# Head-0 PE ordering around the ada column sum, and an earlier start of weight rounding in the first FFN pair

A Trainium2 kernel in raw Bass, reviewed for correctness before it was run.

## The reference

~~~python
import jax, jax.numpy as jnp
from jax import lax
import numpy as np
D_MODEL = 2048
BATCH = 1
SEQ = 512
DEPTH = 1
GRID_W = 64
CTX_LEN = 256
D_MIX = D_MODEL
D_FOURIER = D_MIX // 2
N_FOURIER_GROUPS = 4
FOURIER_GROUP = D_FOURIER // N_FOURIER_GROUPS
D_LRU = D_MIX - D_FOURIER
N_LRU_HEADS = 8
LRU_HEAD = D_LRU // N_LRU_HEADS
LRU_CONV = 4
LRU_C = 8.0
D_FF = 5632
FFN_CONV = 3
N_MOD = 6
EPS = 1e-6
POS_BASE = 10000.0
kernel_name = "hybrid_fourier_rglru_dit_block"
def rms_norm(x, g):
    xf = x.astype(jnp.float32)
    y = xf * lax.rsqrt(jnp.mean(xf * xf, axis=-1, keepdims=True) + EPS)
    return (y * g.astype(jnp.float32)).astype(x.dtype)
def depthwise_conv(x, w, b, left):
    k_w = w.shape[0]
    n = x.shape[1]
    xp = jnp.pad(x, ((0, 0), (left, k_w - 1 - left), (0, 0)))
    y = b
    for k in range(k_w):
        y = y + xp[:, k:k + n] * w[k]
    return y
def grid_pos_embed(n_tokens, dtype):
    rows = n_tokens // GRID_W
    row = jnp.repeat(jnp.arange(rows, dtype=jnp.float32), GRID_W)
    col = jnp.tile(jnp.arange(GRID_W, dtype=jnp.float32), rows)
    quarter = D_MODEL // 4
    freqs = POS_BASE ** (-jnp.arange(quarter, dtype=jnp.float32) / quarter)
    def enc(p):
        ang = p[:, None] * freqs[None, :]
        return jnp.concatenate([jnp.sin(ang), jnp.cos(ang)], axis=-1)
    return jnp.concatenate([enc(row), enc(col)], axis=-1).astype(dtype)
def modulation(cond, w_ada, b_ada):
    m = jax.nn.silu(cond) @ w_ada + b_ada
    return [t[:, None, :] for t in jnp.split(m, N_MOD, axis=-1)]
def modulate(h, shift, scale):
    return h * (1 + scale) + shift
def mixer_inputs(h, w_in, conv_w, conv_b):
    proj = h @ w_in
    u_f, u_x, u_g = jnp.split(proj, [D_FOURIER, D_FOURIER + D_LRU], axis=-1)
    x_c = depthwise_conv(u_x, conv_w, conv_b, LRU_CONV // 2)
    return u_f, x_c, u_g
def lru_coeffs(x_c, w_a, b_a, w_x, b_x, lam):
    bsz, n, _ = x_c.shape
    xh = x_c.reshape(bsz, n, N_LRU_HEADS, LRU_HEAD)
    r = jax.nn.sigmoid((jnp.einsum('blhi,hij->blhj', xh, w_a).reshape(bsz, n, D_LRU) + b_a).astype(jnp.float32))
    i = jax.nn.sigmoid((jnp.einsum('blhi,hij->blhj', xh, w_x).reshape(bsz, n, D_LRU) + b_x).astype(jnp.float32))
    log_a = LRU_C * r * jax.nn.log_sigmoid(lam.astype(jnp.float32))
    a = jnp.exp(log_a)
    inp = jnp.sqrt(-jnp.expm1(2.0 * log_a)) * i * x_c.astype(jnp.float32)
    return a, inp
def linear_scan(a, b, h0, reverse):
    if h0 is not None:
        if reverse:
            b = b.at[:, -1].add(a[:, -1] * h0)
        else:
            b = b.at[:, 0].add(a[:, 0] * h0)
    def combine(e1, e2):
        a1, b1 = e1
        a2, b2 = e2
        return a1 * a2, a2 * b1 + b2
    _, h = lax.associative_scan(combine, (a, b), reverse=reverse, axis=1)
    return h
def bi_rglru(x_c, w_a, b_a, w_x, b_x, lam, h0_fwd, h0_bwd):
    a_f, i_f = lru_coeffs(x_c, w_a[0], b_a[0], w_x[0], b_x[0], lam[0])
    h_f = linear_scan(a_f, i_f, h0_fwd, reverse=False)
    a_b, i_b = lru_coeffs(x_c, w_a[1], b_a[1], w_x[1], b_x[1], lam[1])
    h_b = linear_scan(a_b, i_b, h0_bwd, reverse=True)
    return h_f, h_b
def fourier_mix(u_f, w_f, b_f):
    bsz, n, _ = u_f.shape
    ug = u_f.reshape(bsz, n, N_FOURIER_GROUPS, FOURIER_GROUP).astype(jnp.float32)
    f = jnp.fft.fft2(ug, axes=(1, 3), norm="ortho").real.astype(u_f.dtype)
    y = jnp.einsum('blgc,gcd->blgd', f, w_f).reshape(bsz, n, D_FOURIER)
    return y + b_f
def mixer_output(u_f, h_f, h_b, u_g, w_f, b_f, w_out):
    y_fourier = fourier_mix(u_f, w_f, b_f)
    y_lru = (h_f + h_b).astype(u_g.dtype) * jax.nn.gelu(u_g, approximate=True)
    return jnp.concatenate([y_fourier, y_lru], axis=-1) @ w_out
def conv_ffn(h, w_up, conv_w, conv_b, w_down):
    up = depthwise_conv(h @ w_up, conv_w, conv_b, FFN_CONV // 2)
    g, v = jnp.split(up, 2, axis=-1)
    return (jax.nn.gelu(g, approximate=True) * v) @ w_down
def setup_inputs(seed: int = 0) -> dict:
    key = jax.random.key(seed)
    ks = jax.random.split(key, 32)
    f32 = jnp.float32
    nrm = lambda k, shape, s: jax.random.normal(k, shape, f32) * s
    u = jax.random.uniform(ks[16], (DEPTH, 2, D_LRU), f32, 0.9, 0.999)
    a_base = u ** (1.0 / LRU_C)
    lam = jnp.log(a_base) - jnp.log1p(-a_base)
    return {
        "x": nrm(ks[0], (BATCH, SEQ, D_MODEL), 1.0),
        "c": nrm(ks[1], (BATCH, D_MODEL), 1.0),
        "ctx": nrm(ks[2], (BATCH, CTX_LEN, D_MODEL), 1.0),
        "c_ctx": nrm(ks[3], (D_MODEL,), 1.0),
        "w_ada": nrm(ks[4], (DEPTH, D_MODEL, N_MOD * D_MODEL), 0.5 * D_MODEL ** -0.5),
        "b_ada": nrm(ks[5], (DEPTH, N_MOD * D_MODEL), 0.01),
        "g_mix_pre": 1.0 + nrm(ks[6], (DEPTH, D_MODEL), 0.02),
        "g_mix_post": 1.0 + nrm(ks[7], (DEPTH, D_MODEL), 0.02),
        "g_ffn_pre": 1.0 + nrm(ks[8], (DEPTH, D_MODEL), 0.02),
        "g_ffn_post": 1.0 + nrm(ks[9], (DEPTH, D_MODEL), 0.02),
        "w_in": nrm(ks[10], (DEPTH, D_MODEL, D_FOURIER + 2 * D_LRU), D_MODEL ** -0.5),
        "conv_lru_w": nrm(ks[11], (DEPTH, LRU_CONV, D_LRU), LRU_CONV ** -0.5),
        "conv_lru_b": nrm(ks[12], (DEPTH, D_LRU), 0.01),
        "w_rec_gate": nrm(ks[13], (DEPTH, 2, N_LRU_HEADS, LRU_HEAD, LRU_HEAD), LRU_HEAD ** -0.5),
        "b_rec_gate": nrm(ks[14], (DEPTH, 2, D_LRU), 0.01),
        "w_in_gate": nrm(ks[15], (DEPTH, 2, N_LRU_HEADS, LRU_HEAD, LRU_HEAD), LRU_HEAD ** -0.5),
        "b_in_gate": nrm(ks[17], (DEPTH, 2, D_LRU), 0.01),
        "lru_lambda": lam,
        "w_fourier": nrm(ks[18], (DEPTH, N_FOURIER_GROUPS, FOURIER_GROUP, FOURIER_GROUP), FOURIER_GROUP ** -0.5),
        "b_fourier": nrm(ks[19], (DEPTH, D_FOURIER), 0.01),
        "w_out": nrm(ks[20], (DEPTH, D_MIX, D_MODEL), D_MIX ** -0.5),
        "w_up": nrm(ks[21], (DEPTH, D_MODEL, 2 * D_FF), D_MODEL ** -0.5),
        "conv_ffn_w": nrm(ks[22], (DEPTH, FFN_CONV, 2 * D_FF), FFN_CONV ** -0.5),
        "conv_ffn_b": nrm(ks[23], (DEPTH, 2 * D_FF), 0.01),
        "w_down": nrm(ks[24], (DEPTH, D_FF, D_MODEL), D_FF ** -0.5),
    }
def reference(x, c, ctx, c_ctx, w_ada, b_ada, g_mix_pre, g_mix_post, g_ffn_pre, g_ffn_post,
              w_in, conv_lru_w, conv_lru_b, w_rec_gate, b_rec_gate, w_in_gate, b_in_gate,
              lru_lambda, w_fourier, b_fourier, w_out, w_up, conv_ffn_w, conv_ffn_b, w_down):
    n_lat = x.shape[1]
    x = x + grid_pos_embed(n_lat, x.dtype)[None]
    for l in range(DEPTH):
        last = l == DEPTH - 1
        sh1, sc1, gt1, sh2, sc2, gt2 = modulation(c, w_ada[l], b_ada[l])
        csh1, csc1, cgt1, csh2, csc2, cgt2 = modulation(c_ctx[None], w_ada[l], b_ada[l])
        lru_p = (w_rec_gate[l], b_rec_gate[l], w_in_gate[l], b_in_gate[l], lru_lambda[l])
        hc = modulate(rms_norm(ctx, g_mix_pre[l]), csh1, csc1)
        uf_c, xc_c, ug_c = mixer_inputs(hc, w_in[l], conv_lru_w[l], conv_lru_b[l])
        hf_c, hb_c = bi_rglru(xc_c, *lru_p, None, None)
        hx = modulate(rms_norm(x, g_mix_pre[l]), sh1, sc1)
        uf_x, xc_x, ug_x = mixer_inputs(hx, w_in[l], conv_lru_w[l], conv_lru_b[l])
        hf_x, hb_x = bi_rglru(xc_x, *lru_p, hf_c[:, -1], hb_c[:, 0])
        y_x = mixer_output(uf_x, hf_x, hb_x, ug_x, w_fourier[l], b_fourier[l], w_out[l])
        x = x + gt1 * rms_norm(y_x, g_mix_post[l])
        hx2 = modulate(rms_norm(x, g_ffn_pre[l]), sh2, sc2)
        x = x + gt2 * rms_norm(conv_ffn(hx2, w_up[l], conv_ffn_w[l], conv_ffn_b[l], w_down[l]), g_ffn_post[l])
        if not last:
            y_c = mixer_output(uf_c, hf_c, hb_c, ug_c, w_fourier[l], b_fourier[l], w_out[l])
            ctx = ctx + cgt1 * rms_norm(y_c, g_mix_post[l])
            hc2 = modulate(rms_norm(ctx, g_ffn_pre[l]), csh2, csc2)
            ctx = ctx + cgt2 * rms_norm(conv_ffn(hc2, w_up[l], conv_ffn_w[l], conv_ffn_b[l], w_down[l]), g_ffn_post[l])
    return x
_drawn_inputs = setup_inputs
def setup_inputs(seed=0):
    import zlib
    import numpy as np
    out = dict(_drawn_inputs(seed))
    spreads = {}
    factors = {'ctx': 5.817,
     'b_ada': 4.136,
     'g_mix_pre': 7.998,
     'g_mix_post': 8.0,
     'g_ffn_pre': 24.392,
     'g_ffn_post': 31.977,
     'conv_lru_b': 8.0,
     'b_rec_gate': 64.0,
     'b_in_gate': 64.0,
     'b_fourier': 64.0,
     'conv_ffn_b': 49.079}
    for name, (base, spread) in spreads.items():
        noise = np.random.default_rng([zlib.crc32(name.encode()), seed]).standard_normal(out[name].shape)
        drawn = base * np.exp(spread * noise) if base else spread * noise
        out[name] = __import__('jax').numpy.asarray(drawn.astype(out[name].dtype))
    for name, factor in factors.items():
        out[name] = (out[name] * factor).astype(out[name].dtype)
    return out
~~~

## The kernel before

This version passed the check below.

Parts that the change does not touch are left out, as marked.

~~~python
from contextlib import ExitStack, contextmanager
import numpy as np
import concourse.bass as bass
from concourse import mybir
F32 = mybir.dt.float32
F32R = mybir.dt.float32r
ALU = mybir.AluOpType
ACT = mybir.ActivationFunctionType
ds = bass.ds
P = 128
D = 2048
KT = D // P
L = 512
C = 256
GRID = 64
HEADS = 8
GROUPS = 4
GW = 256
FT = 5632 // P
CH = 4
NCH = FT // CH
RING = 4
UNIT = 8 * P
NFREQ = L // 2 + 2
EPS = 1e-6
U_HEADS = 4 * HEADS
U_FOUR = 4 * GROUPS
U_OUT = 2 * KT
U_FFN = 2 * 2 * FT + NCH * KT // 2
UNITS = U_HEADS + U_FOUR + U_OUT + U_FFN
NADA = 4
ASLOTS = 4
ACOL = 256
NBG = (6 * D - NADA * 1024) // ACOL
BGU = KT // 2
FFN_ADA = NBG - 2
PAR = {}
NPAR = 0
# ... lines 39 to 43 left out
LATE = {}
NPOS = NLATE = 0
for _name, _n in (("row_pos", 8 * (L // GRID)), ("col_pos", 8 * GRID), ("ffn_conv_w", 3 * 2 * FT), ("ffn_conv_b", 2 * FT)):
    LATE[_name] = (NLATE, _n)
    NLATE += _n
    if _name == "col_pos":
        NPOS = NLATE
class Chain:
# ... lines 52 to 59 left out
    def loop(self, start, stop, per):
        first = self.base + self.k
        with self.eng.Fori(start, stop) as i:
            self.base, self.k = (i - start) * per + first, 0
            yield i
            assert self.k == per, (self.k, per)
        self.base, self.k = first + (stop - start) * per, 0
def build(nc, x_t, ctx_t, par_d, late_d, stream, ada0, adabg, gates_d, tabs_d, out_t):
    ctx = ExitStack()
    with ctx:
        def sem(name):
            return ctx.enter_context(nc.semaphore(name))
        def sbuf(stack, name, shape, dt=F32, side=None):
            return stack.enter_context(nc.sbuf_tensor(name, shape, dt, side=side))
# ... lines 74 to 86 left out
        def pcol(name, a=0, n=None):
            at, width = PAR[name]
            return par[:, ds(at + a, width if n is None else n)]
        def lcol(t, name, a=0, n=None):
            at, width = LATE[name]
            return t[:, ds(at + a, width if n is None else n)]
        def tile(t, k, a=0, b=L):
            return t[:, ds(k * L + a, b - a)]
# ... lines 95 to 155 left out
            act_lo = sbuf(s, "act_lo", [P, CH, L], F32R)
        fin.close()
        bank = [ctx.enter_context(nc.psum_tensor(f"bank{i}", [P, 512], F32)) for i in range(8)]
        par_in, pos_in, late_in = sem("par_in"), sem("pos_in"), sem("late_in")
        x_in, c_in = [sem(f"x_in{i}") for i in range(4)], sem("c_in")
        raw_in = [sem(f"raw_in{i}") for i in range(RING)]
        hi_done, lo_done = sem("hi_done"), sem("lo_done")
        ada0_used = sem("ada0_used")
        ada_in = [sem(f"ada_in{i}") for i in range(ASLOTS)]
        rows_copied, turned, mod_made = sem("rows_copied"), sem("turned"), sem("mod_made")
        ada_eaten, ada_summed, ada_read = sem("ada_eaten"), sem("ada_summed"), sem("ada_read")
        act_chain, dve_chain = sem("act_chain"), sem("dve_chain")
        csig_done, csil_done, exp_lam, decay_done = sem("csig_done"), sem("csil_done"), sem("exp_lam"), sem("decay_done")
        x_posed, sq_done, sq_added = sem("x_posed"), sem("sq_done"), sem("sq_added")
        totals, std_done, rms_done = sem("totals"), sem("std_done"), sem("rms_done")
        h_pre, h_rounded, h_ready = sem("h_pre"), sem("h_rounded"), sem("h_ready")
        ux_done, ug_done, gates_done = sem("ux_done"), sem("ug_done"), sem("gates_done")
        xc_seed, xc_done, xc_round, xc_split = sem("xc_seed"), sem("xc_done"), sem("xc_round"), sem("xc_split")
        gate_in, gate_hi, gate_lo = sem("gate_in"), sem("gate_hi"), sem("gate_lo")
        gelu_done, gates_read, exp_done, gap_done, root_done, scan_done, head_done = (
            sem(n) for n in ("gelu_done", "gates_read", "exp_done", "gap_done", "root_done", "scan_done", "head_done"))
        tab_in, tab_hi, tab_lo = sem("tab_in"), sem("tab_hi"), sem("tab_lo")
        uf_done, uf_copied, eo_done, eo_rounded, eo_split = (
            sem(n) for n in ("uf_done", "uf_copied", "eo_done", "eo_rounded", "eo_split"))
        m_done, m_rounded, m_split = sem("m_done"), sem("m_rounded"), sem("m_split")
        nyq_done, nyq_read = sem("nyq_done"), sem("nyq_read")
        p_done, p_rounded, p_split = sem("p_done"), sem("p_rounded"), sem("p_split")
        yf_done, yf_read = sem("yf_done"), sem("yf_read")
        yc_rounded, yc_ready = sem("yc_rounded"), sem("yc_ready")
        y_done, y_copied = sem("y_done"), sem("y_copied")
        y_normed, x1_done, x1_squared, x1_summed = (
            sem("y_normed"), (sem("x1_dve"), sem("x1_pool")), sem("x1_squared"), sem("x1_summed"))
        h2_pre, h2_rounded, h2_ready = ((sem(n + "_dve"), sem(n + "_pool")) for n in ("h2_pre", "h2_rounded", "h2_ready"))
        up_g, up_v, seed_g, seed_v = sem("up_g"), sem("up_v"), sem("seed_g"), sem("seed_v")
        conv_g, conv_v, ffn_gelu, ffn_prod = sem("conv_g"), sem("conv_v"), sem("ffn_gelu"), sem("ffn_prod")
        ffn_round, ffn_split = sem("ffn_round"), sem("ffn_split")
        down_done, down_added = sem("down_done"), sem("down_added")
        f_normed, out_ready, stored = sem("f_normed"), (sem("out_dve"), sem("out_pool")), sem("stored")
        def positions(x, tables, k, n):
            piece = x[:, k:k + n, :].rearrange("p k (r c) -> p k r c", c=GRID)
            if k < KT // 2:
                rows = L // GRID
                pos = lcol(tables, "row_pos", rows * k, rows * n).rearrange("p (k r o) -> p k r o", k=n, o=1)
            else:
                pos = lcol(tables, "col_pos", GRID * (k - KT // 2), GRID * n).rearrange("p (k o c) -> p k o c", k=n, o=1)
            return piece, piece, pos.broadcast_to([P, n, L // GRID, GRID])
        block = ctx.enter_context(nc.Block())
        GATE_BANKS = ((3, 5), (6, 1))
        POOL_SUM = [k for k in range(KT) if k % 3 != 2]
        POOL_H2 = [k for k in range(KT) if k % 3 == 2]
        def shared(sems, pool_tiles, k):
            mine = k in pool_tiles
            return sems[mine], sum((j in pool_tiles) == mine for j in range(k + 1))
        R_FOUR = U_HEADS // RING
        R_OUT = R_FOUR + U_FOUR // RING
        R_FFN = R_OUT + U_OUT // RING
        ROUNDS = UNITS // RING
        ADA_ROUNDS = NADA * KT // RING
        @block.sync
        def _(sp):
            def load_unit(rnd, s):
                if isinstance(rnd, int) and rnd == 0:
                    sp.wait_ge(ada0_used, NADA * KT - RING + s + 1)
                else:
                    sp.wait_ge(lo_done, rnd * RING + s - 3)
                sp.dma_start(w_raw[:, s, :], stream[rnd * RING + s]).then_inc(raw_in[s], 16)
            def load_ada(chunk, q):
                if not (isinstance(chunk, int) and chunk == 0 and q < ASLOTS):
                    sp.wait_ge(ada_eaten, chunk * BGU + q - ASLOTS + 1)
                sp.dma_start(ada_raw[:, q % ASLOTS, :], adabg[chunk * BGU + q]).then_inc(ada_in[q % ASLOTS], 16)
            def load_ada0(r):
                for s in range(RING):
                    if not isinstance(r, int) or r > 0:
                        sp.wait_ge(ada0_used, r * RING + s - 3)
                    sp.dma_start(w_raw[:, s, :], ada0[r * RING + s]).then_inc(raw_in[s], 16)
# ... lines 231 to 243 left out
            def head_loads(h):
                if not isinstance(h, int):
                    sp.wait_ge(gate_lo, h)
                sp.dma_start(g_raw[:, :], gates_d[h]).then_inc(gate_in, 16)
                if isinstance(h, int):
                    for q in range(BGU):
                        load_ada(0, q)
# ... lines 251 to 264 left out
            def four_loads(g):
                if not isinstance(g, int):
                    sp.wait_ge(tab_lo, g + 5)
                    sp.dma_start(wf_raw[:, :], tabs_d[g + 5, :, 0:2 * GW]).then_inc(tab_in, 16)
# ... lines 269 to 335 left out
        def _(act):
            chain = Chain(act, act_chain)
            sq_n = [0]
            def round_unit(rnd, s):
                act.wait_ge(raw_in[s], rnd * 16 + 16 * (ADA_ROUNDS + 1))
                nc.scalar.activation(w_hi[:, s, :], w_raw[:, s, :], ACT.Copy).then_inc(hi_done, 1)
            def square(dst, src, n):
                if not (isinstance(n, int) and n < 2):
                    act.wait_ge(sq_added, n - 1)
                nc.scalar.activation(dst, src, ACT.Square).then_inc(sq_done, 1)
# ... lines 346 to 370 left out
            for c in range(NADA):
                if c == NADA - 1:
                    round_unit(0, 0)
                if c > 0:
                    copy_rows(c, 1)
                if 0 < c < NADA - 1:
                    copy_rows(c + 1, 0)
                if c == NADA - 1:
                    round_unit(0, 1)
                for k in range(4 * c, 4 * c + 4):
                    act.wait_ge(h_pre, 2 * k + 1)
# ... lines 382 to 384 left out
                    nc.scalar.activation(hc_hi[:, k, :], c0[:, k, :], ACT.Identity,
                                         bias=mod_c[:, k:k + 1]).then_inc(h_rounded, 1)
            round_unit(0, 2)
            round_unit(0, 3)
            def head(h):
                first = isinstance(h, int)
                act.wait_ge(gate_in, h * 16 + 16)
                if not first:
                    act.wait_ge(gates_done, h * 2)
                nc.scalar.activation(g_hi[:, :], g_raw[:, :], ACT.Copy).then_inc(gate_hi, 1)
# ... lines 395 to 398 left out
                nc.scalar.activation(xc[:, 0:C], bank[2][:, 0:C], ACT.Identity, bias=bias, scale=taps).then_inc(xc_seed, 1)
                round_unit(h + 1, 0)
                round_unit(h + 1, 1)
                act.wait_ge(xc_done, h + 1)
                nc.scalar.activation(xc_hi[:, :], xc[:, :], ACT.Copy).then_inc(xc_round, 1)
# ... lines 404 to 406 left out
                for d in range(2):
                    act.wait_ge(gates_done, h * 2 + d + 1)
                    if not first:
                        act.wait_ge(scan_done, h * 2 + d - 1)
                    br, bi = pcol("gate_b", h * 4 + 2 * d, 1), pcol("gate_b", h * 4 + 2 * d + 1, 1)
# ... lines 412 to 416 left out
                chain.wait()
                if not first:
                    act.wait_ge(head_done, h)
                for d in range(2):
                    chain.step(nc.scalar.activation(lru_u[:, d, :], lru_r[:, d, :], ACT.Tanh,
                                                    scale=decay[:, 1, ds(h * 2 + d, 1)]))
                for d in range(2):
                    nc.scalar.activation(lru_r[:, d, :], lru_r[:, d, :], ACT.Exp,
                                         scale=decay[:, 2, ds(h * 2 + d, 1)]).then_inc(exp_done, 1)
                round_unit(h + 1, 2)
                round_unit(h + 1, 3)
                for d in range(2):
                    act.wait_ge(gap_done, h * 2 + d + 1)
# ... lines 430 to 433 left out
            def round_table(n, dst, src):
                act.wait_ge(tab_in, 80 if isinstance(n, int) else n * 16 + 16)
                nc.scalar.activation(dst, src[:, 0:dst.shape[-1]], ACT.Copy).then_inc(tab_hi, 1)
            def fourier_input(g, t):
                n = g * 2 + t
                act.wait_ge(uf_done, n + 1)
                round_unit(g + R_FOUR + 1, 2 * t)
                round_unit(g + R_FOUR + 1, 2 * t + 1)
                if isinstance(g, int) and t == 0:
                    act.wait_ge(head_done, HEADS)
                else:
                    act.wait_ge(eo_split, n)
                nc.scalar.activation(u_sb[:, :], bank[t][:, :], ACT.Copy).then_inc(uf_copied, 1)
                act.wait_ge(eo_done, n + 1)
                if not (isinstance(g, int) and g == 0):
                    act.wait_ge(p_done, g)
                nc.scalar.activation(nyq[:, t, 0:1], u_sb[:, C:C + 1], ACT.Copy)
# ... lines 451 to 489 left out
            with act.Fori(0, KT // 2 - 1) as i:
                for t in range(2):
                    out_tile(i, t)
                    round_unit(i + R_OUT + 1, 2 * t)
                    round_unit(i + R_OUT + 1, 2 * t + 1)
            out_tile(KT // 2 - 1, 0)
            round_unit(R_FFN, 0)
            round_unit(R_FFN, 1)
            out_tile(KT // 2 - 1, 1)
            std(2, bank[6], ss1[:, :])
            act.wait_ge(sq_added, 3 * KT)
            for k in range(KT):
                act.wait_ge(*shared(x1_done, POOL_SUM, k))
                if k > 1:
                    act.wait_ge(x1_summed, k - 1)
                nc.scalar.activation(sq1[:, k % 2, :], x1[:, k, :], ACT.Square).then_inc(x1_squared, 1)
                if k in (5, 9):
                    round_unit(R_FFN, 2 + k // 8)
            std(3, bank[5], ss1[:, :])
            act.wait_ge(late_in, 16)
            for k in range(KT):
                shift = mod_x[:, 3 * KT + k:3 * KT + k + 1]
                act.wait_ge(*shared(h2_pre, POOL_H2, k))
                if k in POOL_H2:
                    chain.step(nc.scalar.activation(tile(acc, k), tile(acc, k), ACT.Identity,
                                                    bias=shift, scale=gain_f[:, k:k + 1]))
                    chain.wait()
                    nc.scalar.activation(h_hi[:, k, :], tile(acc, k), ACT.Copy).then_inc(h2_rounded[1], 1)
                else:
                    nc.scalar.activation(h_hi[:, k, :], tile(acc, k), ACT.Identity, bias=shift).then_inc(h2_rounded[0], 1)
            def seed(f, src, dst, tile, done):
                nc.scalar.activation(dst, src, ACT.Identity, bias=lcol(late_par, "ffn_conv_b", tile, 1),
                                     scale=lcol(late_par, "ffn_conv_w", tile * 3 + 1, 1)).then_inc(done, 1)
            def round_act(q):
                nc.scalar.activation(act_hi[:, q, :], cg[:, q % 2, :], ACT.Copy).then_inc(ffn_round, 1)
            def pair(c, p, rnd):
                n = c * CH + p
                act.wait_ge(up_g, n + 1)
                round_unit(rnd, 0)
                round_unit(rnd, 1)
                if not (isinstance(c, int) and p == 0):
                    act.wait_ge(ffn_prod, n)
                    if p > 0 and not isinstance(c, int):
                        act.wait_ge(down_done, c * KT)
                    round_act((p - 1) % CH)
                if not (isinstance(c, int) and p < 2):
                    act.wait_ge(ffn_split, n - 1)
                seed(n, bank[2 * (p % 2)][:, :], cg[:, p % 2, :], n, seed_g)
                act.wait_ge(up_v, n + 1)
                round_unit(rnd, 2)
                round_unit(rnd, 3)
                seed(n, bank[2 * (p % 2) + 1][:, :], cv[:, :], n + FT, seed_v)
                act.wait_ge(conv_g, n + 1)
                nc.scalar.activation(cg[:, p % 2, :], cg[:, p % 2, :], ACT.Gelu_apprx_tanh).then_inc(ffn_gelu, 1)
            for p in range(CH):
                pair(0, p, R_FFN + p + 1)
            with act.Fori(1, NCH) as c:
                r0 = c * 6 + R_FFN - 2
                pair(c, 0, r0 + 1)
                for j in range(4):
                    act.wait_ge(down_done, c * KT + 4 * j + 4 - KT)
                    round_unit(r0 + 2 + j // 2, 2 * (j % 2))
                    round_unit(r0 + 2 + j // 2, 2 * (j % 2) + 1)
                for p in range(1, CH):
                    pair(c, p, r0 + 3 + p)
            act.wait_ge(ffn_prod, FT)
            round_act(CH - 1)
            act.wait_ge(ffn_split, FT)
            act.wait_ge(down_done, (NCH - 1) * KT + 4)
            round_unit(ROUNDS - 1, 0)
            round_unit(ROUNDS - 1, 1)
            act.wait_ge(down_done, (NCH - 1) * KT + 8)
            round_unit(ROUNDS - 1, 2)
            round_unit(ROUNDS - 1, 3)
            for m in range(KT):
                act.wait_ge(down_added, (NCH - 1) * KT + m + 1)
# ... lines 566 to 568 left out
        def _(pe):
# ... lines 570 to 577 left out
            def ada_half(c, half):
                for q in range(8):
                    s = q % RING
                    pe.wait_ge(raw_in[s], c * 64 + 32 * half + 16 * (q // RING) + 16)
                    for i in range(2):
                        k = 2 * q + i
                        mm = nc.tensor.matmul(bank[half][0:2, :], csil[:, 2 * k:2 * k + 2], w_raw[:, s, 512 * i:512 * i + 512],
                                              start=k == 0, stop=k == KT - 1)
                    mm.then_inc(ada0_used, 1)
            def turn(c, half):
                pe.wait_ge(rows_copied, c * 2 + half + 1)
                if half == 0 and not (isinstance(c, int) and c == 0):
                    pe.wait_ge(mod_made, c)
                for j in range(4):
                    mm = nc.tensor.matmul(bank[5][:, 8 * half + 2 * j:8 * half + 2 * j + 2], ada_rows[0:2, P * j:P * j + P],
                                          ident[0:2, 0:2], start=True, stop=True)
                mm.then_inc(turned, 1)
            pe.wait_ge(csil_done, 1)
            ada_half(0, 0)
# ... lines 597 to 611 left out
            turn(NADA - 1, 1)
            def half_job(out, rnd, s, half, ready=None):
                pe.wait_ge(lo_done, rnd * RING + s + half + 1)
                for j in range(8):
                    k = 8 * half + j
                    if ready is not None:
                        pe.wait_ge(*ready(k))
                    w, w_l = unit(s + half, j)
                    mm = three(out, w, w_l, h_hi[:, k, :], h_lo[:, k, :], k == 0, k == KT - 1)
                return mm
            def job(out, rnd, s, ready=None):
                for half in range(2):
                    mm = half_job(out, rnd, s, half, ready)
                return mm
            def sum_ada(n, b):
                pe.wait_ge(ada_eaten, n * BGU + BGU)
                for j in range(2):
                    mm = nc.tensor.matmul(b[:, j:j + 1], ada_acc[:, P * j:P * j + P], ones[:, 0:1], start=True, stop=True)
                mm.then_inc(ada_summed, 1)
            def head(h):
                first = isinstance(h, int)
                for half in range(2):
                    pe.wait_ge(lo_done, h * RING + half + 1)
                    for j in range(8):
                        k = 8 * half + j
                        if first:
                            pe.wait_ge(h_ready, k + 1)
                        w, w_l = unit(half, j)
                        three(bank[0][:, :], w, w_l, h_hi[:, k, :], h_lo[:, k, :], k == 0, k == KT - 1)
                        mm = three(bank[2][:, 0:C], w, w_l, hc_hi[:, k, :], hc_lo[:, k, :], k == 0, k == KT - 1)
                mm.then_inc(ux_done, 1)
                if not first:
                    pe.wait_ge(gates_read, h * 2)
                sum_ada(h, bank[5])
                mm = job(bank[1][:, :], h, 2)
                mm.then_inc(ug_done, 1)
                pe.wait_ge(xc_split, h + 1)
                pe.wait_ge(gate_lo, h + 1)
                pe.wait_ge(ada_read, h + 1)
                for d in range(2):
                    xb, cb = GATE_BANKS[d]
                    w2 = [(g_hi[:, P * j:P * j + P], g_lo[:, P * j:P * j + P]) for j in (2 * d, 2 * d + 1)]
                    for t, (w, w_l) in enumerate(w2):
                        three(bank[xb + t][:, :], w, w_l, xc_hi[:, C:C + L], xc_lo[:, C:C + L], True, True)
                    if d == 1:
                        pe.wait_ge(gelu_done, h + 1)
                    for t, (w, w_l) in enumerate(w2):
                        mm = three(bank[cb][:, C * t:C * t + C], w, w_l, xc_hi[:, 0:C], xc_lo[:, 0:C], True, True)
                    mm.then_inc(gates_done, 1)
            head(0)
            with pe.Fori(1, HEADS) as h:
                head(h)
            def weights_dft(g):
                pe.wait_ge(tab_lo, g + 5 if not isinstance(g, int) else 3)
                if not isinstance(g, int):
                    pe.wait_ge(m_split, g * 2)
                for t in range(2):
                    for cs in range(2):
                        for j in range(2):
                            at = slice(GW * j + P * t, GW * j + P * t + P)
                            mm = three(bank[6 + t][:, GW * cs:GW * cs + GW], chan_hi[:, cs, at], chan_lo[:, cs, at],
                                       wf_hi[:, j, :], wf_lo[:, j, :], j == 0, j == 1)
                mm.then_inc(m_done, 1)
            def channel_mix(g):
                pe.wait_ge(eo_split, g * 2 + 2)
                pe.wait_ge(m_split, g * 2 + 2)
                for dt in range(2):
                    for t in range(2):
                        for i, m in enumerate((m_hi, m_lo)):
                            mm = nc.tensor.matmul(bank[1][:, 2 * dt:2 * dt + 2], m[:, t, P * dt:P * dt + P], nyq[:, t, :],
                                                  start=(t == 0 and i == 0), stop=(t == 1 and i == 1))
                mm.then_inc(nyq_done, 1)
                for cs in range(2):
                    for nt in range(2):
                        for t in range(2):
                            at = slice(P * nt, P * nt + P)
                            mm = three(bank[4 + cs][:, GW * nt:GW * nt + GW], eo_hi[:, t, cs, at], eo_lo[:, t, cs, at],
                                       m_hi[:, t, GW * cs:GW * cs + GW], m_lo[:, t, GW * cs:GW * cs + GW], t == 0, t == 1)
                mm.then_inc(p_done, 1)
            def token_dft(g, g_next=True):
                pe.wait_ge(p_split, g * 2 + 2)
                pe.wait_ge(m_split, g * 2 + (4 if g_next else 2))
                for dt in range(2):
                    for cs in range(2):
                        out = bank[(2, 6)[dt] + cs]
                        for nt in range(2):
                            at = slice(GW * nt + P * dt, GW * nt + P * dt + P)
                            f = slice(NFREQ * nt, NFREQ * nt + NFREQ)
                            mm = three(out[:, 0:NFREQ], p_hi[:, cs, at], p_lo[:, cs, at],
                                       tok_hi[:, cs, f], tok_lo[:, cs, f], nt == 0, nt == 1)
                mm.then_inc(yf_done, 1)
            def fourier_tile(g, t):
                job(bank[t][:, :], g + R_FOUR, 2 * t).then_inc(uf_done, 1)
            fourier_tile(0, 0)
            pe.wait_ge(gates_read, 2 * HEADS)
            sum_ada(HEADS, bank[3])
            fourier_tile(0, 1)
            weights_dft(0)
            with pe.Fori(1, GROUPS) as g:
# ... lines 711 to 714 left out
                weights_dft(g)
                sum_ada(g * 2 + HEADS - 1, bank[3])
                pe.wait_ge(nyq_read, g)
                fourier_tile(g, 1)
                pe.wait_ge(ada_read, g * 2 + HEADS)
                token_dft(g - 1)
                sum_ada(g * 2 + HEADS, bank[4])
            pe.wait_ge(ada_read, HEADS + 2 * GROUPS - 1)
            channel_mix(GROUPS - 1)
# ... lines 724 to 731 left out
            AT_OUT = HEADS + 2 * GROUPS - 1
            sum_ada(AT_OUT, bank[3])
            with pe.Fori(1, KT // 2) as i:
                for t in range(2):
                    pe.wait_ge(sq_done, i * 2 + t - 1 + 2 * KT)
                    job(bank[t][:, :], i + R_OUT, 2 * t).then_inc(y_done, 1)
                    pe.wait_ge(ada_read, i * 2 + AT_OUT - 1 + t)
                    sum_ada(i * 2 + AT_OUT - 1 + t, bank[3])
            pe.wait_ge(sq_added, 3 * KT)
            token_totals(ss1[:, :], bank[6])
            for k in range(KT):
                pe.wait_ge(x1_squared, k + 1)
                nc.tensor.matmul(bank[5][:, :], ones, sq1[:, k % 2, :], start=k == 0,
                                 stop=k == KT - 1).then_inc(x1_summed if k < KT - 1 else totals, 1)
            def up_pair(c, p, rnd):
                n = c * CH + p
                if not (isinstance(c, int) and c == 0 and p < 2):
                    pe.wait_ge(conv_v, n - 1)
                b = 2 * (p % 2)
                job(bank[b][:, :], rnd, 0).then_inc(up_g, 1)
                job(bank[b + 1][:, :], rnd, 2).then_inc(up_v, 1)
            def down(c, rnd, at=0):
                if at == 0:
                    pe.wait_ge(ffn_split, c * CH + CH)
                for m in range(at, KT):
                    s, u = m // 2 % RING, m // 2
                    if m % 2 == 0:
                        pe.wait_ge(lo_done, rnd * RING + u + 1)
                    if not (isinstance(c, int) and c == 0 and m < 4):
                        pe.wait_ge(down_added, c * KT + m - 3)
                    for k in range(CH):
                        w, w_l = unit(s, CH * (m % 2) + k)
                        mm = three(bank[4 + m % 4][:, :], w, w_l, act_hi[:, k, :], act_lo[:, k, :], k == 0, k == CH - 1)
                    mm.then_inc(down_done, 1)
            for p in range(CH):
                if p == 0:
                    for half in range(2):
                        pe.wait_ge(lo_done, R_FFN * RING + half + 3)
                        for j in range(8):
                            k = 8 * half + j
                            pe.wait_ge(*shared(h2_ready, POOL_H2, k))
                            for t, done in enumerate((up_g, up_v)):
                                mm = three(bank[t][:, :], *unit(2 * t + half, j), h_hi[:, k, :], h_lo[:, k, :], k == 0, k == KT - 1)
                                if k == KT - 1:
                                    mm.then_inc(done, 1)
                else:
                    up_pair(0, p, R_FFN + p)
                if p < 2:
                    sum_ada(FFN_ADA + p, bank[4 + p])
            up_pair(1, 0, R_FFN + CH)
            pe.wait_ge(ada_read, NBG)
            down(0, R_FFN + CH + 1)
            for p in range(1, CH):
                up_pair(1, p, R_FFN + CH + 2 + p)
            with pe.Fori(2, NCH) as c:
                r0 = c * 6 + R_FFN - 2
                up_pair(c, 0, r0)
                down(c - 1, r0 + 1)
                for p in range(1, CH):
                    up_pair(c, p, r0 + 2 + p)
            c, rnd = NCH - 1, ROUNDS - 2
            pe.wait_ge(ffn_split, FT - 1)
            for m in range(4):
                pe.wait_ge(lo_done, rnd * RING + m // 2 + 1)
                pe.wait_ge(down_added, c * KT + m - 3)
                for k in range(CH - 1):
                    three(bank[4 + m][:, :], *unit(m // 2, CH * (m % 2) + k), act_hi[:, k, :], act_lo[:, k, :], k == 0, False)
            pe.wait_ge(ffn_split, FT)
            for m in range(4):
                three(bank[4 + m][:, :], *unit(m // 2, CH * (m % 2) + CH - 1), act_hi[:, CH - 1, :], act_lo[:, CH - 1, :],
                      False, True).then_inc(down_done, 1)
            down(c, rnd, 4)
            pe.wait_ge(sq_added, 4 * KT)
            token_totals(ss2[:, :], bank[0])
        @block.vector
        def _(dve):
            chain = Chain(dve, dve_chain)
            v = nc.vector
            def add_square(ss, sq, n, first=False):
                dve.wait_ge(sq_done, n + 1)
                if first:
                    v.tensor_copy(ss, sq).then_inc(sq_added, 1)
                else:
                    dve.wait_ge(sq_added, n)
                    v.tensor_tensor(ss, ss, sq, ALU.add).then_inc(sq_added, 1)
# ... lines 817 to 824 left out
            def eat_ada(n, q0, q1):
                for q in range(q0, q1):
                    dve.wait_ge(ada_in[q % ASLOTS], n * (16 * BGU // ASLOTS) + 16 * (q // ASLOTS) + 16)
                    for i in range(2):
                        k = 2 * q + i
                        rows, scale = ada_raw[:, q % ASLOTS, ACOL * i:ACOL * i + ACOL], csil[:, 2 * k:2 * k + 1]
                        if k == 0:
                            ins = v.tensor_scalar(ada_acc[:, :], rows, scale, None, ALU.mult)
                        else:
                            if i == 0:
                                dve.wait_ge(ada_eaten, n * BGU + q)
                            else:
                                chain.wait()
                            ins = v.scalar_tensor_tensor(ada_acc[:, :], rows, scale, ada_acc[:, :], ALU.mult, ALU.add)
                        if i == 0:
                            chain.step(ins)
                        else:
                            ins.then_inc(ada_eaten, 1)
            t1, t2, t3 = (small[:, KT * i:KT * i + KT] for i in range(3))
# ... lines 844 to 868 left out
            for k in range(KT):
                if k % 4 == 0:
                    dve.wait_ge(x_in[k // 4], 16)
                    v.tensor_tensor(*positions(x0, pos0, k, 4), ALU.add).then_inc(x_posed, 1)
                add_square(ss_x[:, :], sq0[:, k % 2, :], k, first=(k == 0))
            for k in range(KT):
                add_square(ss_c[:, :], sq0[:, k % 2, 0:C], KT + k, first=(k == 0))
            def part(t, c):
                return t[:, 0:2 * KT].rearrange("p (h k) -> p h k", h=2)[:, :, 4 * c:4 * c + 4]
# ... lines 878 to 904 left out
            def convolve(h):
                segments = ((bank[0], C, L), (bank[2], 0, C))
                dve.wait_ge(xc_seed, h * 2 + 2)
                for tap, off in ((0, -2), (1, -1), (3, 1)):
                    w = pcol("lru_conv_w", h * 4 + tap, 1)
                    for b, at, n in segments:
# ... lines 911 to 914 left out
                        ins = v.scalar_tensor_tensor(dst, b[:, lo + off:hi + off], w, dst, ALU.mult, ALU.add)
                        if tap == 3 and at == 0:
                            ins.then_inc(xc_done, 1)
                        else:
                            chain.step(ins)
            def finish_head(h):
                for d in range(2):
# ... lines 922 to 924 left out
                    if d == 0:
                        ins = v.tensor_tensor_scan(lru_u[:, d, :], lru_r[:, d, :], lru_i[:, d, :], 0.0, ALU.mult, ALU.add)
                    else:
                        a, b, o = (t[:, d, C - 1::-1] for t in (lru_r, lru_i, lru_u))
                        chain.step(v.tensor_tensor_scan(o, a, b, 0.0, ALU.mult, ALU.add))
# ... lines 930 to 938 left out
            def head(h):
                first = isinstance(h, int)
                dve.wait_ge(gate_hi, h + 1)
                v.tensor_tensor(g_lo[:, :], g_raw[:, :], g_hi[:, :].bitcast(F32), ALU.subtract).then_inc(gate_lo, 1)
                if first:
                    eat_ada(0, 0, BGU)
                convolve(h)
                dve.wait_ge(xc_round, h + 1)
                v.tensor_tensor(xc_lo[:, :], xc[:, :], xc_hi[:, :].bitcast(F32), ALU.subtract).then_inc(xc_split, 1)
                take_ada(h, bank[5])
                if not first:
                    finish_head(h - 1)
                eat_ada(h + 1, 0, BGU)
# ... lines 952 to 969 left out
            def fourier_input(g, t):
                n = g * 2 + t
                dve.wait_ge(uf_copied, n + 1)
                if not (isinstance(g, int) and t == 0):
                    dve.wait_ge(eo_split, n)
                if not isinstance(g, int) and t == 0:
                    chain.wait()
                u, rev = u_sb[:, 1:C], u_sb[:, L - 1:C:-1]
# ... lines 978 to 1001 left out
            def fourier_output(g, g_next=True):
                dve.wait_ge(yf_done, g + 1)
                cosine = eo[:, :, :].rearrange("p t c -> p (t c)")
                dve.wait_ge(eo_split, g * 2 + (4 if g_next else 2))
                for dt in range(2):
                    a, b = bank[(2, 6)[dt]], bank[(3, 7)[dt]]
# ... lines 1008 to 1059 left out
            AT_OUT = HEADS + 2 * GROUPS - 1
            def out_tiles(i, ada=2):
                for t in range(2):
                    m = i * 2 + t
                    first = isinstance(i, int) and m == 0
                    if first:
                        eat_ada(AT_OUT, 0, BGU)
# ... lines 1067 to 1112 left out
            def pair(c, p):
                n = c * CH + p
                if not (isinstance(c, int) and n == 0):
                    split_act(n - 1, (p - 1) % CH)
                dve.wait_ge(seed_g, n + 1)
                convolve_ffn(bank[2 * (p % 2)], cg[:, p % 2, :], n, conv_g)
                dve.wait_ge(seed_v, n + 1)
                convolve_ffn(bank[2 * (p % 2) + 1], cv[:, :], n + FT, conv_v)
                dve.wait_ge(conv_v, n + 1)
# ... lines 1122 to 1188 left out
def kernel(**inputs):
# ... lines 1190 to 1238 left out
    args = [nc.dram_tensor(n, val.shape, F32, kind="ExternalInput").ap() for n, val in arrays.items()]
    out = nc.dram_tensor("out_t", (P, KT, L), F32, kind="ExternalOutput").ap()
# ... lines 1241 to 1245 left out
~~~

## The change

The change removes two stalls at phase boundaries. In the first LRU head the tensor engine no longer waits for the vector engine to finish the first background modulation chunk before it computes the gate branch; that column sum now follows the `ug` job. In the first FFN pair, which walks both output banks half by half, a new semaphore `up_half` tells the scalar engine that the first half's weight slots are free. Rounding of the next round's unit 0 can then overlap the second half's matmuls.

~~~diff
--- before.py
+++ after.py
@@ -185,9 +185,9 @@
         y_done, y_copied = sem("y_done"), sem("y_copied")
         y_normed, x1_done, x1_squared, x1_summed = (
             sem("y_normed"), (sem("x1_dve"), sem("x1_pool")), sem("x1_squared"), sem("x1_summed"))
         h2_pre, h2_rounded, h2_ready = ((sem(n + "_dve"), sem(n + "_pool")) for n in ("h2_pre", "h2_rounded", "h2_ready"))
-        up_g, up_v, seed_g, seed_v = sem("up_g"), sem("up_v"), sem("seed_g"), sem("seed_v")
+        up_half, up_g, up_v, seed_g, seed_v = sem("up_half"), sem("up_g"), sem("up_v"), sem("seed_g"), sem("seed_v")
         conv_g, conv_v, ffn_gelu, ffn_prod = sem("conv_g"), sem("conv_v"), sem("ffn_gelu"), sem("ffn_prod")
         ffn_round, ffn_split = sem("ffn_round"), sem("ffn_split")
         down_done, down_added = sem("down_done"), sem("down_added")
         f_normed, out_ready, stored = sem("f_normed"), (sem("out_dve"), sem("out_pool")), sem("stored")
@@ -523,10 +523,15 @@
             def round_act(q):
                 nc.scalar.activation(act_hi[:, q, :], cg[:, q % 2, :], ACT.Copy).then_inc(ffn_round, 1)
             def pair(c, p, rnd):
                 n = c * CH + p
-                act.wait_ge(up_g, n + 1)
-                round_unit(rnd, 0)
+                if isinstance(c, int) and n == 0:
+                    act.wait_ge(up_half, 1)
+                    round_unit(rnd, 0)
+                    act.wait_ge(up_g, 1)
+                else:
+                    act.wait_ge(up_g, n + 1)
+                    round_unit(rnd, 0)
                 round_unit(rnd, 1)
                 if not (isinstance(c, int) and p == 0):
                     act.wait_ge(ffn_prod, n)
                     if p > 0 and not isinstance(c, int):
@@ -641,11 +646,13 @@
                         mm = three(bank[2][:, 0:C], w, w_l, hc_hi[:, k, :], hc_lo[:, k, :], k == 0, k == KT - 1)
                 mm.then_inc(ux_done, 1)
                 if not first:
                     pe.wait_ge(gates_read, h * 2)
-                sum_ada(h, bank[5])
+                    sum_ada(h, bank[5])
                 mm = job(bank[1][:, :], h, 2)
                 mm.then_inc(ug_done, 1)
+                if first:
+                    sum_ada(h, bank[5])
                 pe.wait_ge(xc_split, h + 1)
                 pe.wait_ge(gate_lo, h + 1)
                 pe.wait_ge(ada_read, h + 1)
                 for d in range(2):
@@ -773,8 +780,10 @@
                             for t, done in enumerate((up_g, up_v)):
                                 mm = three(bank[t][:, :], *unit(2 * t + half, j), h_hi[:, k, :], h_lo[:, k, :], k == 0, k == KT - 1)
                                 if k == KT - 1:
                                     mm.then_inc(done, 1)
+                                elif k == 7 and t == 1:
+                                    mm.then_inc(up_half, 1)
                 else:
                     up_pair(0, p, R_FFN + p)
                 if p < 2:
                     sum_ada(FFN_ADA + p, bank[4 + p])
~~~

## The check

The check is the build for the chip, then a run in the instruction-level simulator with its race detector on. The run must end, and the outputs must be finite and agree with the reference within bounds. The ways it can end:

A. it passes
B. a data race: two accesses to the same memory (SBUF, PSUM or DRAM) that nothing orders, a PSUM bank conflict among them
C. a semaphore race: a wait that different increments can meet, or an increment or clear that is not ordered with a wait and can change what the wait sees
D. deadlock or hang: instructions wait on each other for ever, whether the build finds the cycle, the simulator stops, or the run times out
E. NaN or inf turns up in an output or on the way
F. wrong values: finite, but they differ from the reference by more than the check allows
G. a read of memory that was never written or still holds another tile's data, or an access out of bounds
H. the build refuses the kernel: no space, an operand or instruction that the hardware rules do not allow, or a check of the builder such as low-precision accumulation
I. the chip stops the program with an error

## The review, before the run

**Slot 0 of `w_hi`/`w_lo` in the first FFN pair.** This is the main risk, because a writer now starts earlier.
- PE reads `unit(2 * t + half, j)`. Half 0 uses slots 0 and 2; half 1 uses slots 1 and 3.
- `up_half` rises on the last matmul of `k == 7 and t == 1`, after every read of slots 0 and 2. The Trainium skill's TensorE page says matmuls finish in program order, so this one increment covers the earlier ones.
- ACT waits `up_half >= 1` and rewrites only slot 0 (`round_unit(rnd, 0)`).
- Slot 1 is still read in half 1. `round_unit(rnd, 1)` comes after `act.wait_ge(up_g, 1)`, and `up_g` sits on k = 15, t = 0, the last read of slot 1.
- Slots 2 and 3 stay behind `up_v`.
- The residual for slot 0 needs the new `w_hi`. Its writer is in left-out lines, but it must follow `hi_done`, and so follows `up_half` too.

**`w_raw`.** Loading round R_FFN+1, slot 0 needs `lo_done >= R_FFN*4 + 1`. The next overwrite needs `(R_FFN+1)*4 + 1`, so it waits for the early rounding and its residual.

**Counts.** `up_half` gets exactly one increment and one wait. The `elif` is reached once, with k = 7 and t = 1. The ACT branch needs a Python int `c` and `n == 0`, so only `pair(0, 0, ...)` takes it; loop trips keep the `up_g, n + 1` path. `hi_done` keeps its order 0, 1, 2, 3. The listing shows a little over a hundred semaphores, below the 256 on the core, of which some are reserved.

**Progress in the FFN.** All ACT work on h2 and round R_FFN precedes `pair(0, 0)`. PE's second half needs `lo_done >= R_FFN*4 + 4` and the remaining `h2_ready`; neither depends on the new wait. `seed` on bank 0 still follows `up_g`.

**Bank 5 in head 0.** Old contents come from `turn` and are read before DVE reaches `eat_ada(0, 0, BGU)`. `sum_ada` still waits `ada_eaten >= 8`, so that protection moves with it. The gate matmuls write bank 5 only after `pe.wait_ge(ada_read, h + 1)`, still below the sum. For later heads the sum stays behind `gates_read`, with the same effect as before.

**Bank 1 in head 0.** The `ug` job may now run before `eat_ada` ends. Bank 1 was last used by `ada_half(c, 1)`. Its copy is proved by `rows_copied`, which `turn(NADA - 1, 1)` already waits for. `h_ready` up to 16 was awaited in the `ux` loop.

**What `ug_done` used to imply.** It formerly also proved that DVE had finished `eat_ada(0)`. The gelu that consumes bank 1 is in left-out lines, so this deserves the least trust. ACT visibly waits `xc_done` before `xc_hi`, and DVE emits `convolve(0)` after `eat_ada(0)`. A gelu placed after `xc_hi`, as the gap suggests, keeps the old ordering through that path.

**Deadlock in head 0.**
- The job needs `lo_done` 3 and 4, from `round_unit(0, 2)` and `round_unit(0, 3)`, both before ACT's `head(0)`.
- `eat_ada(0)` needs SP loads whose own wait in `load_ada` is only on `ada_eaten`.
- `convolve(0)` needs `ux_done`, which precedes everything moved.
- DVE raises `xc_split`, then calls `take_ada(0, bank[5])`. PE has issued `sum_ada(0)` before it waits for `xc_split` or `ada_read`, so no cycle forms.

**`ada_acc`.** Chunk 1 overwrites it only after `take_ada(0)`, which consumes the sum. The later PE read is therefore still ordered.

**Numerics, shapes and build.** No operand, accumulation flag or rounding changes. An increment on a matmul with `stop` false already exists in `ada_half`. No new memory is read.

The remaining doubt is a hidden consumer that relied on the old timing of `ug_done`, or on `hi_done` of round R_FFN+1 implying `up_g`.

Chances: A 93%, B 3%, C 1%, D 1.5%, E 0.2%, F 0.5%, G 0.3%, H 0.4%, I 0.1%.
Forecast: A

## The result

The version passed the check.

## Which parts matter

Each of these was run through the same check:

- the change without its part at lines 527 to 528 (from `act.wait_ge(up_g, n + 1)`) of the kernel before: passed the check
- the change without its part at lines 777 to 777 (from `else:`) of the kernel before: deadlocked ("DeadlockException: Deadlock detected! / simulate(): machine quiescent with 45 timeline(s) still parked — deadlock: /   core 0 I-1194: parked on SemWait { wait: SyncWait { sync_type: semaphore, id: 112, ant_name: Some("hi_done"), wait_mode: sem_ge_reg, wait_value: None, wait_reg: Some("Pool_tmp_1191") }, receive_overhead_ns: 35 }")

## Why

**Slot 0 of `w_hi` and `w_lo` in the first FFN pair.** ACT now writes slot 0 while PE is still inside the same walk.
- PE reads `unit(2 * t + half, j)`, so half 0 touches slots 0 and 2 and half 1 touches slots 1 and 3.
- The last read of slot 0 is at k = 7, t = 0. The increment sits one step later, under `elif k == 7 and t == 1`.
- The Trainium skill's TensorE page says matmuls start and complete in program order, so that single increment covers every earlier read.
- ACT waits `act.wait_ge(up_half, 1)` and rewrites only `round_unit(rnd, 0)`. The `w_lo` half follows, because its writer waits on `hi_done`; the deadlock message shows such a wait on a Pool register.

An increment at k = 6 would have left the k = 7, t = 0 read unordered with ACT's write. Moving `round_unit(rnd, 1)` above `act.wait_ge(up_g, 1)` would have exposed slot 1, which half 1 still reads. Neither slip was run.

**The pairing of wait and increment.** `up_half` has one increment in the PE walk and one wait in `pair(0, 0, ...)`.
- Without the PE part the check deadlocked. The printed timeline is parked on `hi_done`.
- The code explains this as a starved chain, not a cycle. ACT reaches `act.wait_ge(up_half, 1)` before `round_unit(rnd, 0)`, and no instruction raises the semaphore, so no further `hi_done` is produced.
- In code order PE finishes the p = 0 walk and comes to `sum_ada(FFN_ADA + p, bank[4 + p])`, whose `ada_eaten` wait is met by DVE work in left-out lines; after it `up_pair(0, 1, R_FFN + 1)` waits for `lo_done` of that round, which needs the missing `hi_done`. Only one of the 45 timelines is printed, so the PE step is read from the code.
- Without the ACT part the check passed. ACT then waits for `up_g` as before, and the increment that nobody awaits did no harm in the check. The ACT part therefore adds overlap, not correctness.

**Progress with both parts.** PE's second half needs `lo_done` of round R_FFN and the remaining `h2_ready`. ACT emits all of its work for both before `pair(0, 0, ...)`. The new wait therefore holds back nothing that PE needs to reach k = 7.

**Bank 5 in head 0.** The column sum moved behind `job(bank[1][:, :], h, 2)`.
- It still begins with `pe.wait_ge(ada_eaten, n * BGU + BGU)`.
- It still precedes `pe.wait_ge(ada_read, h + 1)`, and only after that do the gate matmuls write bank 5 from column 0, over the sum.
- In code order DVE raises `xc_split` before `take_ada(h, bank[5])`. PE issues the sum before it waits for `xc_split` or `ada_read`.

Placing the sum after the `ada_read` wait would have made PE wait for a read of a sum it had not yet issued; not run.

**`ada_acc`.** DVE overwrites it in `eat_ada(h + 1, 0, BGU)`, which follows `take_ada(h, bank[5])` in its code. The later PE read stays ahead of that overwrite, as long as the left-out body of `take_ada` waits for the sum.

**Bank 1 in head 0.** The `ug` job can now start before DVE has finished chunk 0. Its gelu is in left-out lines. The later reuse of bank 1 by the d = 1 gates waits for `gelu_done`.

**Later heads.** `sum_ada(h, bank[5])` stays behind `pe.wait_ge(gates_read, h * 2)`, in the old order.

**Not settled.** No run removes the move in `head`. Both passing runs contain it, and in the one without the ACT part it stands beside an increment that nobody awaits. The bodies of `take_ada`, the gelu step and the Pool residual are left out, so those links are inferred. No timing is shown.

## On a chip

The early slot release rests on matmuls completing in program order and on engine-attached increments firing at completion, which the Trainium skill's TensorE and PSUM pages state. Whether the earlier rounding and the moved sum shorten the run on a chip rests on nothing shown.

## The review in hindsight

The forecast was right. The step that decided it was the slot split: "Half 0 uses slots 0 and 2; half 1 uses slots 1 and 3", together with the remark that ACT "rewrites only slot 0". That closed the place where a weight slot is rewritten earlier; the `ug` job, which can now write bank 1 earlier, was judged apart.

The count "exactly one increment and one wait" is borne out by the part run: with the increment removed, the check deadlocks. The review also inferred that the residual "must follow `hi_done`", and the message shows a timeline parked on `hi_done` through a Pool register.

It put the least trust in consumers of `ug_done` in left-out lines. Neither passing run showed a fault there; the one without the ACT part holds that move and, besides it, just an increment that nobody awaits. The review could have noted that the increment lies one step after the last read of slot 0, at t = 0, so the release is slightly later than it needs to be.

## What to carry to other kernels

When a release is moved earlier inside a walk over several weight slots, list which slot each half reads and check that the early writer touches only those already finished. Pair every new semaphore by count: here the wait without its increment deadlocked, while the increment without its wait passed. A deadlock message may name a semaphore further down the chain, so follow it back to the first wait that nothing meets.
